# A change to a kernel

A Trainium2 kernel in Tile for eight cores. Each change is traced through the code before it is run; then its result is given, and at the end why.

## The inputs

From the reference program:

~~~python
D_MODEL = 1024
BATCH = 1
SEQ = 256
DEPTH = 2
N_MOD = 6
CONV_CH = 512
CONV_WIDTH = 31
N_HEADS = 8
HEAD_DIM = 64
ATTN_W = N_HEADS * HEAD_DIM
IDX_HEADS = 8
IDX_DIM = 32
TOPK_MAX = 256
Q_BLOCK = 128
ROPE_THETA = 10000.0
INDEX_SCALE = (IDX_DIM ** -0.5) * (IDX_HEADS ** -0.5)
N_BRANCH = 2
N_GROUPS = 4
EXPERTS_PER_GROUP = 8
N_EXPERTS = N_GROUPS * EXPERTS_PER_GROUP
TOP_K_INNER = 2
D_EXPERT = 256
EPS = 1e-6
IN_SIZES = (CONV_CH, CONV_CH, ATTN_W, HEAD_DIM, HEAD_DIM, IDX_HEADS * IDX_DIM, IDX_DIM, IDX_HEADS, N_BRANCH * D_MODEL)
N_IN = 2 * CONV_CH + ATTN_W + 2 * HEAD_DIM + IDX_HEADS * IDX_DIM + IDX_DIM + IDX_HEADS + N_BRANCH * D_MODEL
kernel_name = "hybrid_conformer_dsa_hmoe_adaln"
_drawn_inputs = setup_float32
def setup_float32(seed: int = 0) -> dict:
    key = jax.random.key(0)
    ks = jax.random.split(key, 32)
    f32 = jnp.float32
    def nrm(k, shape, scale):
        return jax.random.normal(k, shape, f32) * scale
    D = D_MODEL
    return {
        "x": nrm(ks[0], (BATCH, SEQ, D), 1.0),
        "c": nrm(ks[1], (BATCH, D), 1.0),
        "w_ada": nrm(ks[2], (DEPTH, D, N_MOD * D), 0.5 * D ** -0.5),
        "b_ada": nrm(ks[3], (DEPTH, N_MOD * D), 0.02),
        "g_norm1": 1.0 + nrm(ks[4], (DEPTH, D), 0.02),
        "w_in": nrm(ks[5], (DEPTH, D, N_IN), D ** -0.5),
        "q_norm_g": 1.0 + nrm(ks[6], (DEPTH, HEAD_DIM), 0.02),
        "k_norm_g": 1.0 + nrm(ks[7], (DEPTH, HEAD_DIM), 0.02),
        "conv_w": nrm(ks[8], (DEPTH, CONV_WIDTH, CONV_CH), CONV_WIDTH ** -0.5),
        "conv_b": nrm(ks[9], (DEPTH, CONV_CH), 0.02),
        "conv_ln_g": 1.0 + nrm(ks[10], (DEPTH, CONV_CH), 0.02),
        "conv_ln_b": nrm(ks[11], (DEPTH, CONV_CH), 0.02),
        "w_conv_out": nrm(ks[12], (DEPTH, CONV_CH, D), CONV_CH ** -0.5),
        "b_conv_out": nrm(ks[13], (DEPTH, D), 0.02),
        "w_attn_out": nrm(ks[14], (DEPTH, ATTN_W, D), ATTN_W ** -0.5),
        "w_out": nrm(ks[15], (DEPTH, D, D), D ** -0.5),
        "g_norm2": 1.0 + nrm(ks[16], (DEPTH, D), 0.02),
        "w_group": nrm(ks[17], (DEPTH, D, N_GROUPS), D ** -0.5),
        "b_group": nrm(ks[18], (DEPTH, N_GROUPS), 0.01),
        "w_router": nrm(ks[19], (DEPTH, D, N_EXPERTS), D ** -0.5),
        "b_router": nrm(ks[20], (DEPTH, N_EXPERTS), 0.01),
        "w_gate": nrm(ks[21], (DEPTH, N_EXPERTS, D, D_EXPERT), D ** -0.5),
        "w_up": nrm(ks[22], (DEPTH, N_EXPERTS, D, D_EXPERT), D ** -0.5),
        "w_down": nrm(ks[23], (DEPTH, N_EXPERTS, D_EXPERT, D), D_EXPERT ** -0.5),
    }
def setup_float32(seed=0):
    import zlib
    import numpy as np
    out = dict(_drawn_inputs(seed))
    spreads = {}
    factors = {'g_norm1': 5.105,
     'q_norm_g': 8.0,
     'k_norm_g': 8.0,
     'conv_b': 6.818,
     'conv_ln_g': 5.895,
     'conv_ln_b': 8.0,
     'b_conv_out': 8.0,
     'g_norm2': 3.167,
     'b_group': 8.0,
     'b_router': 6.659}
    for name, (base, spread) in spreads.items():
        noise = np.random.default_rng([zlib.crc32(name.encode()), seed]).standard_normal(out[name].shape)
        drawn = base * np.exp(spread * noise) if base else spread * noise
        out[name] = __import__('jax').numpy.asarray(drawn.astype(out[name].dtype))
    for name, factor in factors.items():
        out[name] = (out[name] * factor).astype(out[name].dtype)
    return out
def setup_inputs():
    return {k: jnp.asarray(v).astype(jnp.bfloat16) for k, v in setup_float32(0).items()}
~~~

## The kernel

This version passes the check below. Parts that the changes do not touch are left out, as marked.

~~~python
import numpy as np
import concourse.bass as bass
from concourse import mybir
F32 = mybir.dt.float32
BF = mybir.dt.bfloat16
F16 = mybir.dt.float16
AF = mybir.ActivationFunctionType
ALU = mybir.AluOpType
AX = mybir.AxisListType
G8 = [list(range(8))]
ALL = ("core_a", "core_b", "hbm")
BIG = 1e30
REPL = -3e38
EPS = 1e-6
def input_shard_spec():
    return {
        "x": (None, ALL, None),
        "w_ada": (None, None, ALL),
        "b_ada": (None, ALL),
# ... lines 20 to 28 left out
def _tables():
    def rope(dim):
        inv = (np.float32(10000.0) ** (-np.arange(0, dim, 2, dtype=np.float32) / np.float32(dim))).astype(np.float32)
        ang = np.arange(256, dtype=np.float32)[:, None] * inv[None, :]
        c, s = np.cos(ang).astype(np.float32).T, np.sin(ang).astype(np.float32).T
        rep = 128 // dim
        return np.tile(np.concatenate([c, c], 0), (rep, 1)), np.tile(np.concatenate([s, s], 0), (rep, 1))
    def perm(dim):
        m = np.zeros((128, 128), np.float32)
# ... lines 38 to 43 left out
    p = np.arange(128)
    c64, s64 = rope(64)
    c32, s32 = rope(32)
    ident = np.eye(128, dtype=np.float32)
    selj = (p[:, None] % 32 == np.arange(32)[None, :]).astype(np.float32)
    mask2 = (p[:, None] // 64 == np.arange(2)[None, :]).astype(np.float32)
    mask4 = (p[:, None] // 32 == np.arange(4)[None, :]).astype(np.float32)
    perm64, perm32 = perm(64), perm(32)
    dup32 = np.zeros((128, 256), np.float32)
    dup32[:32, :128] = selj.T
    dup32[:32, 128:] = np.tile(perm32[:32, :32], (1, 4))
    dup64 = np.zeros((128, 256), np.float32)
    dup64[:64, :128] = np.tile(np.eye(64), (1, 2))
    dup64[:64, 128:] = np.tile(perm64[:64, :64], (1, 2))
    hsel = np.zeros((128, 6), np.float32)
# ... lines 59 to 65 stand in the diff
    idb = np.eye(128, dtype=np.float32)
    id2 = (p[:, None] % 64 == np.arange(64)[None, :]).astype(np.float32)
    rep = np.zeros((128, 128), np.float32)
    rep[:32] = selj.T
    oh = np.zeros((128, 4, 128), np.float32)
    for e in range(4):
# ... lines 72 to 78 stand in the diff
    cf_np, own_np, causal_np, cb_np = _tables()
    cf_d = nc.inline_tensor(cf_np, name="ctab_f")
    own_d = nc.inline_tensor(own_np, name="ctab_own")
    cau_d = nc.inline_tensor(causal_np, name="ctab_causal")
    cb_d = nc.inline_tensor(cb_np, name="ctab_b")
    pid = SP.partition_id()
    from contextlib import ExitStack
    with ExitStack() as es:
        cst = es.enter_context(tc.sbuf_pool(name="cst", bufs=1))
        wp = es.enter_context(tc.sbuf_pool(name="wp", bufs=2))
        wp1 = es.enter_context(tc.sbuf_pool(name="wp1", bufs=1))
        moe = es.enter_context(tc.sbuf_pool(name="moe", bufs=4))
        act = es.enter_context(tc.sbuf_pool(name="act", bufs=1))
        ps = es.enter_context(tc.psum_pool(name="ps", bufs=4))
        psy = es.enter_context(tc.psum_pool(name="psy", bufs=1))
        es.enter_context(tc.manual_schedule(engines={mybir.EngineType.PE, mybir.EngineType.SP}))
        class Act:
            keep = {"x", "qb", "vt", "tg", "mc", "maddb", "ho", "h2", "iqb", "kia", "pT", "P"}
            def tile(self, shape, dt, name=None, tag=None, bufs=None):
                n = int(np.prod(shape[1:])) * (4 if dt == F32 else 2)
                if tag is None or tag in self.keep or n < 128:
                    return pool_a.tile(shape, dt, name=name, tag=tag or name, bufs=bufs or 1)
                cls, nb = (("r1k", 14) if n <= 1024 else ("r2k", 5) if n <= 2048 else ("r4k", 1) if tag == "dg" else ("r8k", 4))
                return pool_a.tile(shape, dt, name=name, tag=cls, bufs=nb)
        pool_a = act
        act = Act()
        def pt(shape, dt=F32, name="pst"):
            return ps.tile(shape, dt, name=name, tag="ps")
        after = [None]
        def ld(out, in_):
            d = SP.dma_start(out=out, in_=in_)
            if after[0] is not None:
                tc.add_manual_dep(d.ins, after[0].ins.name, mybir.DependencyInfo(mybir.DependencyClass.Sync, mybir.DependencyReason.DATA), reason="load window")
            return d
        crow = cst.tile([8, 128], BF, name="crow")
# ... lines 114 to 125 stand in the diff
        oh = cb[0:4, 320:832].rearrange("p (e m) -> p e m", e=4)
        w_ada = {}
        def load_ada(l):
            t = wp1.tile([128, 8, 768], BF, name="w_ada", tag="w_ada")
            for hh in range(4):
# ... lines 131 to 145 stand in the diff
        V.memset(onesb[:], 1.0)
        onesD = cst.tile([128, 128], F32, name="onesD")
        V.memset(onesD[:], 1.0 / 1024)
        onesC = cst.tile([64, 64], F32, name="onesC")
        V.memset(onesC[:], 1.0 / 512)
        ones1 = cst.tile([128, 1], F32, name="ones1")
        V.memset(ones1[:], 1.0)
        ones64 = cst.tile([64, 128], F32, name="ones64")
        V.memset(ones64[:], 1.0 / 64)
        epst = cst.tile([128, 1], F32, name="epst")
        V.memset(epst[:], EPS)
        eps64 = cst.tile([128, 1], F32, name="eps64")
        V.memset(eps64[:], 64 * EPS)
        W = {}
        wi = ins["w_in"]
        def kc(ap):
# ... lines 162 to 169 stand in the diff
            ld(ab[:, :, 0, :], kc(wi[l, :, bass.ds(pid * 64, 64)]))
            ld(ab[:, :, 1, :], kc(wi[l, :, bass.ds(pid * 64 + 512, 64)]))
            W[l].update(ab=ab)
        def load_w2(l):
            gt = wp.tile([128, 8, 2, 128], BF, name="w_gt", tag="w_gt")
            ld(gt[:, :, 0, :], kc(wi[l, :, bass.ds(pid * 128 + 1960, 128)]))
            ld(gt[:, :, 1, :], kc(wi[l, :, bass.ds(pid * 128 + 2984, 128)]))
            co = wp.tile([64, 8, 128], BF, name="w_co", tag="w_co")
            ld(co[:], ins["w_conv_out"][l, :, :].rearrange("(b p) n -> p b n", p=64))
            ao = wp.tile([128, 4, 128], BF, name="w_ao", tag="w_ao")
            ld(ao[:], kc(ins["w_attn_out"][l, :, :]))
            W[l].update(gt=gt, co=co, ao=ao)
        def load_rt(l):
            rt = wp.tile([128, 8, 36], BF, name="w_rt", tag="w_rt")
            ld(rt[:, :, 0:4], kc(ins["w_group"][l, :, :]))
            ld(rt[:, :, 4:36], kc(ins["w_router"][l, :, :]))
            W[l].update(rt=rt)
        def load_w3(l):
            wo = wp1.tile([128, 8, 1024], BF, name="w_o", tag="w_o")
            for hh in range(4):
                ld(wo[:, 2 * hh:2 * hh + 2, :], kc(ins["w_out"][l, 256 * hh:256 * hh + 256, :]))
            W[l].update(wo=wo)
        def load_e(l, e):
            g = moe.tile([128, 8, 256], BF, name="w_g", tag="w_g")
            ld(g[:], ins["w_gate"][l, e, :, :].rearrange("(c p) n -> p c n", p=128))
            u = moe.tile([128, 8, 256], BF, name="w_u", tag="w_u")
            ld(u[:], ins["w_up"][l, e, :, :].rearrange("(c p) n -> p c n", p=128))
            d = moe.tile([128, 2, 1024], BF, name="w_d", tag="w_d")
            ld(d[:], ins["w_down"][l, e, :, :].rearrange("(c p) n -> p c n", p=128))
            return g, u, d
        def xchg(out, in_, kind, pat):
            with tc.collective(replica_groups=G8, shared_outs=[out[:]], sems=1) as cc:
                (recv,) = cc.sems
                n = cc.remote_dma_broadcast_einops(out[:], in_[:], remote_sem=recv, **{kind: pat})
                return cc.wait_inc(recv, n, acquire=[out[:]])
        def rsq(dst, src, eps=epst):
            y0 = act.tile(list(dst.shape), F32, name="rsy", tag="rsy")
            S.activation(y0[:], src[:], AF.Sqrt, bias=eps[:dst.shape[0]])
            V.reciprocal(out=dst[:], in_=y0[:])
        def split(hi, lo, src):
            V.tensor_copy(out=hi, in_=src)
            V.tensor_tensor(out=lo, in0=src, in1=hi, op=ALU.subtract)
        def transposed(rows, n, nm):
            p = pt([128, n])
            PE.matmul(p[:], lhsT=rows[:], rhs=identb[0:n, 0:n], start=True, stop=True)
            col = cst.tile([128, n], F32, name=nm)
# ... lines 216 to 219 left out
        S.activation(th[:], ccol, AF.Tanh, scale=0.5)
        sc = act.tile([128, 8], F32, name="c_s")
        V.scalar_tensor_tensor(out=sc[:], in0=th[:], scalar=1.0, in1=ccol, op0=ALU.add, op1=ALU.mult)
        sc2 = act.tile([128, 8], F32, name="c_s2")
        V.tensor_scalar(out=sc2[:], in0=sc[:], scalar1=0.5, scalar2=None, op0=ALU.mult)
        chl = cst.tile([128, 8, 2], F16, name="chl")
        split(chl[:, :, 0], chl[:, :, 1], sc2[:])
        col1 = transposed(rows1, 48, "col1")
# ... lines 228 to 230 left out
        moda, modA, hgate = {}, {}, {}
        def ada(l):
            pm = pt([128, 6, 4, 2])
            for hf in range(4):
                for m in range(6):
                    for k in range(2):
                        PE.matmul(pm[:, m, hf, :], lhsT=w_ada[l][:, 2 * hf + k, 128 * m:128 * m + 128], rhs=chl[:, 2 * hf + k, :], start=k == 0, stop=k == 1)
            mo = cst.tile([128, 6], F32, name=f"modo{l}")
            V.tensor_reduce(out=mo[:], in_=pm[:].rearrange("p m a b -> p m (a b)"), axis=AX.X, op=ALU.add)
            mo2 = cst.tile([128, 6], F32, name=f"modp{l}")
            V.tensor_tensor(out=mo2[:], in0=mo[:], in1=bacol[l], op=ALU.add)
            ma = cst.tile([128, 8, 6], F32, name=f"moda{l}")
            wma = xchg(ma, mo2, "repeat", "R p f -> S p R f")
            if l == 0:
                after[0] = wma
            m = moda[l] = ma[:].rearrange("p r i -> p (r i)")
            for i, (j, g) in enumerate(((8, g1col[l]), (32, g2col[l]))):
                A = cst.tile([128, 8], F32, name=f"A{l}{i}")
                V.scalar_tensor_tensor(out=A[:], in0=m[:, j:j + 8], scalar=1.0, in1=g, op0=ALU.add, op1=ALU.mult)
                modA[(l, i)] = A
# ... lines 251 to 263 stand in the diff
                ct = cst.tile([128, 2, 32], F32, name=f"{nm}{l}")
                GP.tensor_scalar(out=ct[:], in0=own[:, 0:2, :], scalar1=col1[:, j + l:j + l + 1], scalar2=None, op0=ALU.mult)
                lst.append(ct)
        ld(cb[:, 128:], cb_d[:, 128:])
        cau = cst.tile([32, 256], F32, name="cau")
        ld(cau[:], cau_d[bass.ds(pid, 1), :, :].rearrange("o q s -> (o q) s"))
        rows2 = cst.tile([94, 128], BF, name="rows2")
        r2 = rows2[:].rearrange("r (a p) -> r a p", a=2)
        ld(r2[32:94], ins["conv_w"][:, :, :].rearrange("l r p -> (l r) p").unsqueeze(1).broadcast_to([62, 2, 64]))
        ld(r2[0:16], ins["conv_ln_g"][:, :].rearrange("l (r p) -> (l r) p", p=64).unsqueeze(1).broadcast_to([16, 2, 64]))
        ld(r2[16:32], ins["conv_ln_b"][:, :].rearrange("l (r p) -> (l r) p", p=64).unsqueeze(1).broadcast_to([16, 2, 64]))
        brow = cst.tile([1, 2, 64 + 128 + 36], BF, name="brow")
        ld(brow[:, :, 0:64], ins["conv_b"][:, :].unsqueeze(0))
        ld(brow[:, :, 64:192], ins["b_conv_out"][:, :].unsqueeze(0))
# ... lines 278 to 307 stand in the diff
                n = cc.remote_dma_broadcast_einops(hah[:], ho[:, 0], remote_sem=cc.sems[0], repeat="R p c t -> S p R c t")
                n = cc.remote_dma_broadcast_einops(hal[:], ho[:, 1], remote_sem=cc.sems[1], repeat="R p c t -> S p R c t")
                cc.wait_inc(cc.sems[0], n, acquire=[hah[:]])
                wha = cc.wait_inc(cc.sems[1], n, acquire=[hal[:]])
            if l == 0:
                after[0] = wha
                load_ab(0)
            KV = [(k, v) for v in range(2) for k in range(8)]
            HA = (hah, hal)
            def comb(p, shape, nm, **kw):
                t = act.tile(shape, F32, name=nm, tag=nm)
                lo = act.tile(shape, F32, name=nm + "l", tag=nm + "l")
                n = len(shape)
                hi_, lo_ = (p[:, :, i] if n == 3 else p[:, i] for i in range(2))
                S.copy(lo[:], lo_)
                V.tensor_tensor(out=t[:], in0=lo[:], in1=hi_, op=ALU.add)
                return t
            def mm_own(dst, c0, n):
                for k in range(8):
# ... lines 327 to 340 stand in the diff
            V.tensor_tensor(out=ic[:], in0=ikw[0:32].unsqueeze(1).broadcast_to([32, 2, 32]), in1=own[0:32, 2:4, :], op=ALU.mult)
            pik = pt([128, 32])
            for i in range(2):
                PE.matmul(pik[:], lhsT=dup32[i], rhs=ic[:, i], start=i == 0, stop=i == 1)
            V.tensor_copy(out=kvs[:, 1], in_=pik[:])
            kv0 = comb(pkv, [128, 32], "kv0")
            ks = act.tile([64, 32], F32, name="ks", tag="ks")
            S.activation(ks[:], kv0[0:64], AF.Square)
            kc2 = act.tile([64, 2, 32], F32, name="kc2", tag="kc2")
            V.tensor_tensor(out=kc2[:], in0=kv0[0:64].unsqueeze(1).broadcast_to([64, 2, 32]), in1=ctk[l][0:64], op=ALU.mult)
            pkn = pt([128, 32])
            PE.matmul(pkn[:], lhsT=ones64[:], rhs=ks[:], start=True, stop=True)
            kr = act.tile([128, 32], F32, name="kr", tag="kr")
            rsq(kr, pkn)
            pkr = pt([128, 32])
            for i in range(2):
                PE.matmul(pkr[:], lhsT=dup64[i], rhs=kc2[:, i], start=i == 0, stop=i == 1)
# ... lines 358 to 381 stand in the diff
                V.tensor_tensor(out=iqc[:, i], in0=iq0[:], in1=own[:, 2 + i, :].unsqueeze(1).broadcast_to([128, 2, 32]), op=ALU.mult)
            piqr = pt([128, 2, 32])
            for i, pm_ in enumerate((ident, perm32)):
                PE.matmul(piqr[:], lhsT=pm_, rhs=iqc[:, i], start=i == 0, stop=i == 1)
            iqb = act.tile([128, 2, 4, 32], F32, name="iqb", tag="iqb")
            for t in range(2):
                V.tensor_tensor(out=iqb[:, t], in0=piqr[:, t].unsqueeze(1).broadcast_to([128, 4, 32]), in1=mask4.unsqueeze(2).broadcast_to([128, 4, 32]), op=ALU.mult)
            iwm = act.tile([40, 4, 32], F32, name="iwm", tag="iwm")
            V.tensor_tensor(out=iwm[32:40], in0=ikw[32:40].unsqueeze(1).broadcast_to([8, 4, 32]), in1=hj.unsqueeze(2).broadcast_to([8, 4, 32]), op=ALU.mult)
            piw = pt([128, 2])
            PE.matmul(piw[:], lhsT=iwm[32:40].rearrange("p j q -> p (j q)"), rhs=ht, start=True, stop=True)
            iw = act.tile([128, 2], F32, name="iw", tag="iw")
            V.tensor_copy(out=iw[:], in_=piw[:])
# ... lines 395 to 409 stand in the diff
                V.tensor_tensor(out=qc[:, i], in0=q0[:], in1=ctq[l][:, i].unsqueeze(1).broadcast_to([128, 4, 32]), op=ALU.mult)
            qsb = act.tile([128, 4, 2, 32], F32, name="qsb", tag="qsb")
            for e in range(2):
                S.activation(qsb[:, :, e], q0[:], AF.Square, scale=mask2[:, e:e + 1])
            pqr = pt([128, 4, 32])
            for i, pm_ in enumerate((ident, perm64)):
                PE.matmul(pqr[:], lhsT=pm_, rhs=qc[:, i], start=i == 0, stop=i == 1)
            qb = act.tile([128, 4, 2, 32], F32, name="qb", tag="qb")
            for e in range(2):
                V.tensor_scalar(out=qb[:, :, e, :], in0=pqr[:], scalar1=mask2[:, e:e + 1], scalar2=None, op0=ALU.mult)
            pqn = pt([128, 2])
            for t in range(2):
                PE.matmul(pqn[:, t:t + 1], lhsT=qsb[:, 2 * t:2 * t + 2].rearrange("p a e q -> p (a e q)"), rhs=ones1[:], start=True, stop=True)
            qsc = act.tile([128, 2], F32, name="qsc", tag="qsc")
# ... lines 424 to 464 stand in the diff
                PE.matmul(pc[:], lhsT=dgs[l][:, i, :], rhs=gh[:, i:i + 256], start=False, stop=i == 30)
            cy = act.tile([64, 256], F32, name="cy", tag="cy")
            S.copy(cy[:], pc[:])
            ca = act.tile([64, 8, 32], F32, name="ca", tag="ca")
            wca = xchg(ca, cy, "rearrange", "R p (S t) -> S p R t")
            if l == 0:
                after[0] = wca
                load_w3(0)
            pg = psy.tile([128, 2, 256], F32, name="pg", tag="yp2")
            tg = act.tile([128, 2, 256], F32, name="tg", tag="tg")
            def gate(g):
                for k, v in KV:
# ... lines 477 to 482 stand in the diff
            mu = act.tile([64, 32], F32, name="mu", tag="mu")
            S.copy(mu[:], pmu[:])
            xc = act.tile([64, 8, 32], F32, name="xc", tag="xc")
# ... lines 486 to 493 stand in the diff
            for t in range(2):
                mx = act.tile([128, 1], F32, name="mx", tag="mx", bufs=2)
                V.tensor_reduce(out=mx[:], in_=pS[:, t], axis=AX.X, op=ALU.max)
                nmx = act.tile([128, 1], F32, name="nmx", tag="nmx", bufs=2)
                V.tensor_tensor(out=nmx[:], in0=mx[:], in1=nqsc[:, t:t + 1], op=ALU.mult)
                S.activation(P[:, t, :], pS[:, t], AF.Exp, bias=nmx[:], scale=qsc[:, t:t + 1], accum_out=sm[:, t:t + 1])
                ri = act.tile([128, 1], F32, name="ri", tag="ri", bufs=2)
                V.reciprocal(out=ri[:], in_=sm[:, t:t + 1])
                V.tensor_scalar(out=dgi[:, t, :], in0=ident, scalar1=ri[:], scalar2=None, op0=ALU.mult)
            pvr = pt([64, 32])
# ... lines 504 to 506 left out
            rsq(crs, pvr)
            xg = act.tile([64, 8, 32], F32, name="xg", tag="xg")
            GP.tensor_tensor(out=xg[:], in0=xc[:], in1=lnh[:, 8 * l:8 * l + 8].unsqueeze(2).broadcast_to([64, 8, 32]), op=ALU.mult)
            xn = act.tile([64, 8, 32], F32, name="xn", tag="xn")
            GP.tensor_tensor(out=xn[:], in0=xg[:], in1=crs[:].unsqueeze(1).broadcast_to([64, 8, 32]), op=ALU.mult)
            GP.tensor_tensor(out=xn[:], in0=xn[:], in1=lnh[:, 16 + 8 * l:24 + 8 * l].unsqueeze(2).broadcast_to([64, 8, 32]), op=ALU.add)
            xt = act.tile([64, 8, 32], F32, name="xt", tag="xt")
            S.activation(xt[:], xn[:], AF.Tanh)
            cz = act.tile([64, 8, 32], F32, name="cz", tag="cz")
            V.scalar_tensor_tensor(out=cz[:], in0=xt[:], scalar=1.0, in1=xn[:], op0=ALU.add, op1=ALU.mult)
            czh = act.tile([64, 2, 8, 32], F16, name="czh", tag="czh")
            S.copy(czh[:, 0], cz[:])
            V.tensor_tensor(out=czh[:, 1], in0=cz[:], in1=czh[:, 0], op=ALU.subtract)
            cza = act.tile([64, 8, 2, 8, 32], F16, name="cza", tag="cza")
            wcz = xchg(cza, czh, "repeat", "R p h b t -> S p R h b t")
            pT = act.tile([128, 2, 256], F32, name="pT", tag="pT")
            for u in range(2):
                pp = pt([128, 256])
# ... lines 525 to 528 left out
                else:
                    S.copy(pT[:, u, :], pp[:])
            po = pt([128, 4, 32])
            pTv = pT[:].rearrange("p u (a e q) -> p u a e q", e=2, q=32)
            for e in range(2):
                for u in range(2):
                    PE.matmul(po[64 * e:64 * e + 64], lhsT=vt[:, u, :], rhs=pTv[:, u, :, e, :], start=u == 0, stop=u == 1)
            oh_ = act.tile([128, 2, 4, 32], F16, name="oh_", tag="oh_")
# ... lines 537 to 543 stand in the diff
                for v in range(2):
                    PE.matmul(pyc[:], lhsT=w["co"][:, b, :], rhs=cza[:, :, v, b, :], start=False, stop=(b, v) == (7, 1))
            mc = act.tile([128, 256], F32, name="mc", tag="mc")
            V.scalar_tensor_tensor(out=mc[:], in0=tg[:, 0, :], scalar=1.0, in1=pyc[:], op0=ALU.add, op1=ALU.mult)
            pya = pt([128, 256])
            for b in range(4):
                for v in range(2):
                    PE.matmul(pya[:], lhsT=w["ao"][:, b, :], rhs=oa[:, :, v, b, :], start=(b, v) == (0, 0), stop=(b, v) == (3, 1))
            ma = act.tile([128, 256], F32, name="ma", tag="ma")
            V.scalar_tensor_tensor(out=ma[:], in0=tg[:, 1, :], scalar=1.0, in1=pya[:], op0=ALU.add, op1=ALU.mult)
            V.tensor_tensor(out=ma[:], in0=ma[:], in1=mc[:], op=ALU.add)
            mh = act.tile([128, 8, 2, 32], F16, name="mh", tag="mh")
            mav = ma[:].rearrange("p (s t) -> p s t", t=32)
            split(mh[:, :, 0, :], mh[:, :, 1, :], mav)
            mo = act.tile([128, 8, 2, 32], F16, name="mo", tag="mo")
            wmo = xchg(mo, mh, "rearrange", "R p S v t -> S p R v t")
            after[0] = wmo
# ... lines 561 to 564 left out
            x1 = act.tile([128, 8, 32], F32, name="x1", tag="x", bufs=2)
            for hf in range(2):
                cs = slice(4 * hf, 4 * hf + 4)
                pw = pt([128, 4, 2, 32])
# ... lines 569 to 571 left out
                dx = act.tile([128, 4, 32], F32, name="dx", tag="dx", bufs=2)
                S.copy(dx[:], pw[:, :, 1])
                V.tensor_tensor(out=dx[:], in0=dx[:], in1=pw[:, :, 0], op=ALU.add)
                V.tensor_tensor(out=dx[:], in0=dx[:], in1=hgate[l][:, cs].unsqueeze(2).broadcast_to([128, 4, 32]), op=ALU.mult)
                V.tensor_tensor(out=x1[:, cs], in0=x[:, cs], in1=dx[:], op=ALU.add)
            h2 = norm_h(x1, l, 1, "h2")
            NV = 2 if l == 0 else 1
            h2a = act.tile([128, 8, NV, 8, 32], F16, name="h2a", tag="ha")
            h2s = h2[:] if NV == 2 else h2[:, 0:1]
            with tc.collective(replica_groups=G8, shared_outs=[h2a[:]], sems=1) as cc:
                (recv,) = cc.sems
                n = cc.remote_dma_broadcast_einops(h2a[:], h2s, remote_sem=recv, repeat="R p h c t -> S p R h c t")
                wh2 = cc.wait_inc(recv, n, acquire=[h2a[:]])
# ... lines 585 to 594 left out
            pr = pt([32, 36])
# ... lines 596 to 639 left out
            def up(e):
# ... lines 641 to 659 left out
                hh = act.tile([128, 2, 256], F16, name="hh", tag="hh", bufs=2)
# ... lines 661 to 685 left out
            for i in range(4):
                dst = yo[:, :, 2 * i:2 * i + 2, :]
                src = yp[i][:].rearrange("p c (s t) -> p s c t", t=32)
# ... lines 689 to 708 left out
        SP.dma_start(out=outs[0][0, :, :].rearrange("(r p) f -> p r f", p=32), in_=xa[:])
~~~

## The check

Each version is built for the chip and then run in the instruction-level simulator with its race detector on. The run must end, and the outputs must be finite and agree with the reference within bounds. A version can fail by a data race, a semaphore race, a deadlock, NaN or inf, wrong values, a read of memory that it has not written, or a refusal by the build. The simulator fills memory that was never written with NaN and refuses most reads of bytes that still belong to an earlier tile. Tile gives a tile its slot at its first write; tiles of one tag take their slots in the order in which the code first writes them, while other ready work may be reordered; a deadlock over slots is found when the kernel is built.

## Change 1, to the kernel above

~~~diff
--- before.py
+++ after.py
@@ -59,7 +59,7 @@
     for h in range(8):
         hsel[32 + h, h % 4] = 1.0
         hsel[32 + h, 4 + h // 4] = 1.0
-    cf = np.concatenate([ident, perm64, perm32, dup32, dup64, selj, mask2, mask4, hsel], 1)
+    cf = np.concatenate([perm64, perm32, dup32, dup64, selj, mask2, mask4, hsel], 1)
     own = np.stack([c64, s64, c32, s32], 1).reshape(128, 4, 8, 32).transpose(2, 0, 1, 3).copy()
     t = np.arange(256)
     causal = np.where(t[None, :] <= t[:, None], 0.0, -BIG).astype(np.float32).reshape(8, 32, 256)
@@ -72,7 +72,7 @@
         oh[e, e] = 1.0
     cb = np.concatenate([idb, id2, rep, oh.reshape(128, 512)], 1)
     import ml_dtypes
-    return cf.astype(np.float32), own.astype(np.float32), causal, cb.astype(ml_dtypes.bfloat16)
+    return cf.astype(ml_dtypes.bfloat16), own.astype(np.float32), causal, cb.astype(ml_dtypes.bfloat16)
 def kernel(tc, ins, outs):
     nc = tc.nc
     V, S, PE, GP, SP = nc.vector, nc.scalar, nc.tensor, nc.gpsimd, nc.sync
@@ -114,12 +114,6 @@
         SP.dma_start(out=crow[:], in_=ins["c"][0, :].rearrange("(r p) -> r p", p=128))
         cb = cst.tile([128, cb_np.shape[1]], BF, name="cb")
         SP.dma_start(out=cb[:, 0:128], in_=cb_d[:, 0:128])
-        rows1 = cst.tile([48, 128], BF, name="rows1")
-        SP.dma_start(out=rows1[44:48, :].rearrange("l (a p) -> l a p", a=2)[0:2], in_=ins["q_norm_g"][:, :].unsqueeze(1).broadcast_to([2, 2, 64]))
-        SP.dma_start(out=rows1[46:48, :].rearrange("l (a p) -> l a p", a=2), in_=ins["k_norm_g"][:, :].unsqueeze(1).broadcast_to([2, 2, 64]))
-        SP.dma_start(out=rows1[0:16, :], in_=ins["g_norm1"][:, :].rearrange("l (r p) -> (l r) p", p=128))
-        SP.dma_start(out=rows1[16:32, :], in_=ins["g_norm2"][:, :].rearrange("l (r p) -> (l r) p", p=128))
-        SP.dma_start(out=rows1[32:44, :], in_=ins["b_ada"][:, :].rearrange("l (r p) -> (l r) p", p=128))
         identb = cb[:, 0:128]
         id2 = cb[:, 128:192]
         rep = cb[0:32, 192:320]
@@ -131,15 +125,26 @@
                 ld(t[:, 2 * hh:2 * hh + 2, :], ins["w_ada"][l, 256 * hh:256 * hh + 256, :].rearrange("(c p) n -> p c n", p=128))
             w_ada[l] = t
         load_ada(0)
+        rows1 = cst.tile([48, 128], BF, name="rows1")
+        SP.dma_start(out=rows1[44:48, :].rearrange("l (a p) -> l a p", a=2)[0:2], in_=ins["q_norm_g"][:, :].unsqueeze(1).broadcast_to([2, 2, 64]))
+        SP.dma_start(out=rows1[46:48, :].rearrange("l (a p) -> l a p", a=2), in_=ins["k_norm_g"][:, :].unsqueeze(1).broadcast_to([2, 2, 64]))
+        SP.dma_start(out=rows1[0:16, :], in_=ins["g_norm1"][:, :].rearrange("l (r p) -> (l r) p", p=128))
+        SP.dma_start(out=rows1[16:32, :], in_=ins["g_norm2"][:, :].rearrange("l (r p) -> (l r) p", p=128))
+        SP.dma_start(out=rows1[32:44, :], in_=ins["b_ada"][:, :].rearrange("l (r p) -> (l r) p", p=128))
         xrow = cst.tile([32, 1024], BF, name="xrow")
         SP.dma_start(out=xrow[:], in_=ins["x"][0, :, :])
+        cfb = wp1.tile([128, cf_np.shape[1]], BF, name="cfb", tag="w_o")
+        SP.dma_start(out=cfb[:], in_=cf_d[:, :])
         cf = cst.tile([128, cf_np.shape[1]], F32, name="cf")
-        SP.dma_start(out=cf[:], in_=cf_d[:, :])
-        ident, perm64, perm32 = (cf[:, 128 * i:128 * i + 128] for i in range(3))
-        dup32 = [cf[0:32, 384 + 128 * i:512 + 128 * i] for i in range(2)]
-        dup64 = [cf[0:64, 640 + 128 * i:768 + 128 * i] for i in range(2)]
-        selj, mask2, mask4 = cf[:, 896:928], cf[:, 928:930], cf[:, 930:934]
-        hj, ht = cf[32:40, 934:938], cf[32:40, 938:940]
+        V.tensor_copy(out=cf[:], in_=cfb[:])
+        idf = cst.tile([128, 128], F32, name="idf")
+        V.tensor_copy(out=idf[:], in_=identb)
+        ident = idf[:]
+        perm64, perm32 = (cf[:, 128 * i:128 * i + 128] for i in range(2))
+        dup32 = [cf[0:32, 256 + 128 * i:384 + 128 * i] for i in range(2)]
+        dup64 = [cf[0:64, 512 + 128 * i:640 + 128 * i] for i in range(2)]
+        selj, mask2, mask4 = cf[:, 768:800], cf[:, 800:802], cf[:, 802:806]
+        hj, ht = cf[32:40, 806:810], cf[32:40, 810:812]
         own = cst.tile([128, 4, 32], F32, name="own")
         SP.dma_start(out=own[:], in_=own_d[bass.ds(pid, 1), :, :, :].rearrange("o p a t -> p (o a) t"))
         onesb = cst.tile([1, 256], BF, name="onesb")
@@ -162,8 +167,10 @@
             return ap.rearrange("(c p) n -> p c n", p=128)
         def load_w1(l):
             qkvi = wp1.tile([128, 8, 936], BF, name="w_qkvi", tag="w_qkvi")
-            for hh in range(4):
-                ld(qkvi[:, 2 * hh:2 * hh + 2, :], kc(wi[l, 256 * hh:256 * hh + 256, 1024:1960]))
+            for hh in range(2):
+                ld(qkvi[:, 4 * hh:4 * hh + 4, 512:936], kc(wi[l, 512 * hh:512 * hh + 512, 1536:1960]))
+            for hh in range(2):
+                ld(qkvi[:, 4 * hh:4 * hh + 4, 0:512], kc(wi[l, 512 * hh:512 * hh + 512, 1024:1536]))
             W[l] = dict(qkvi=qkvi)
         def load_ab(l):
             ab = wp.tile([128, 8, 2, 64], BF, name="w_ab", tag="w_ab")
@@ -251,13 +258,40 @@
             hg = cst.tile([128, 8], F32, name=f"hg{l}")
             V.tensor_scalar(out=hg[:], in0=m[:, 16:24], scalar1=0.5, scalar2=None, op0=ALU.mult)
             hgate[l] = hg
+        def norm_h(x, l, i, nm):
+            if (l, i) != (0, 0):
+                A, sh = modA[(l, i)], moda[l][:, 24 * i:24 * i + 8]
+            sq = act.tile([128, 8, 32], F32, name="sq", tag="sq")
+            S.activation(sq[:], x[:], AF.Square)
+            xA = act.tile([128, 8, 32], F32, name="xA", tag="xA")
+            if (l, i) != (0, 0):
+                V.tensor_tensor(out=xA[:], in0=x[:], in1=A[:].unsqueeze(2).broadcast_to([128, 8, 32]), op=ALU.mult)
+            rd = act.tile([128, 32], F32, name="rd", tag="rd")
+            V.tensor_reduce(out=rd[:], in_=sq[:].rearrange("p c t -> p t c"), axis=AX.X, op=ALU.add)
+            pr = pt([128, 32])
+            PE.matmul(pr[:], lhsT=onesD[:], rhs=rd[:], start=True, stop=True)
+            rs = act.tile([128, 32], F32, name="rs", tag="rs")
+            rsq(rs, pr)
+            if (l, i) == (0, 0):
+                ada(0)
+                load_w1(0)
+                A, sh = modA[(l, i)], moda[l][:, 24 * i:24 * i + 8]
+                V.tensor_tensor(out=xA[:], in0=x[:], in1=A[:].unsqueeze(2).broadcast_to([128, 8, 32]), op=ALU.mult)
+            t2 = act.tile([128, 8, 32], F32, name="t2", tag="t2")
+            V.tensor_tensor(out=t2[:], in0=xA[:], in1=rs[:].unsqueeze(1).broadcast_to([128, 8, 32]), op=ALU.mult)
+            ho = act.tile([128, 2, 8, 32], F16, name=nm, tag=nm)
+            shb = sh.unsqueeze(2).broadcast_to([128, 8, 32])
+            V.tensor_tensor(out=ho[:, 0], in0=t2[:], in1=shb, op=ALU.add)
+            t3 = act.tile([128, 8, 32], F32, name="t3", tag="t3")
+            V.tensor_tensor(out=t3[:], in0=t2[:], in1=shb, op=ALU.add)
+            V.tensor_tensor(out=ho[:, 1], in0=t3[:], in1=ho[:, 0], op=ALU.subtract)
+            return ho
         px = pt([128, 8, 32])
         for c in range(8):
             PE.matmul(px[:, c, :], lhsT=xrow[:, 128 * c:128 * c + 128], rhs=identb[0:32, 0:32], start=True, stop=True)
         x = act.tile([128, 8, 32], F32, name="x", tag="x", bufs=2)
         V.tensor_copy(out=x[:], in_=px[:])
-        ada(0)
-        load_w1(0)
+        ho = norm_h(x, 0, 0, "ho")
         ctq, ctk = [], []
         for l in range(2):
             for lst, nm, j in ((ctq, "ctq", 44), (ctk, "ctk", 46)):
@@ -278,30 +312,10 @@
         ld(brow[:, :, 192:196], ins["b_group"][:, :].unsqueeze(0))
         ld(brow[:, :, 196:228], ins["b_router"][:, :].unsqueeze(0))
         exq = {}
-        def norm_h(x, l, i, nm):
-            A, sh = modA[(l, i)], moda[l][:, 24 * i:24 * i + 8]
-            sq = act.tile([128, 8, 32], F32, name="sq", tag="sq")
-            S.activation(sq[:], x[:], AF.Square)
-            xA = act.tile([128, 8, 32], F32, name="xA", tag="xA")
-            V.tensor_tensor(out=xA[:], in0=x[:], in1=A[:].unsqueeze(2).broadcast_to([128, 8, 32]), op=ALU.mult)
-            rd = act.tile([128, 32], F32, name="rd", tag="rd")
-            V.tensor_reduce(out=rd[:], in_=sq[:].rearrange("p c t -> p t c"), axis=AX.X, op=ALU.add)
-            pr = pt([128, 32])
-            PE.matmul(pr[:], lhsT=onesD[:], rhs=rd[:], start=True, stop=True)
-            rs = act.tile([128, 32], F32, name="rs", tag="rs")
-            rsq(rs, pr)
-            t2 = act.tile([128, 8, 32], F32, name="t2", tag="t2")
-            V.tensor_tensor(out=t2[:], in0=xA[:], in1=rs[:].unsqueeze(1).broadcast_to([128, 8, 32]), op=ALU.mult)
-            ho = act.tile([128, 2, 8, 32], F16, name=nm, tag=nm)
-            shb = sh.unsqueeze(2).broadcast_to([128, 8, 32])
-            V.tensor_tensor(out=ho[:, 0], in0=t2[:], in1=shb, op=ALU.add)
-            t3 = act.tile([128, 8, 32], F32, name="t3", tag="t3")
-            V.tensor_tensor(out=t3[:], in0=t2[:], in1=shb, op=ALU.add)
-            V.tensor_tensor(out=ho[:, 1], in0=t3[:], in1=ho[:, 0], op=ALU.subtract)
-            return ho
         for l in range(2):
             w = W[l]
-            ho = norm_h(x, l, 0, "ho")
+            if l > 0:
+                ho = norm_h(x, l, 0, "ho")
             hah = act.tile([128, 8, 8, 32], F16, name="hah", tag="hah")
             hal = act.tile([128, 8, 8, 32], F16, name="hal", tag="hal")
             with tc.collective(replica_groups=G8, shared_outs=[hah[:], hal[:]], sems=2) as cc:
@@ -327,14 +341,11 @@
                     PE.matmul(dst, lhsT=w["qkvi"][:, k, c0:c0 + n], rhs=ho[:, :, k, :], start=k == 0, stop=k == 7)
             pikw = pt([40, 2, 32])
             mm_own(pikw[:], 896, 40)
+            pkv = pt([128, 2, 32])
+            mm_own(pkv[:], 512, 128)
             piq = pt([128, 2, 2, 32])
             for m in range(2):
                 mm_own(piq[:, m], 640 + 128 * m, 128)
-            pkv = pt([128, 2, 32])
-            mm_own(pkv[:], 512, 128)
-            pq = pt([128, 4, 2, 32])
-            for m in range(4):
-                mm_own(pq[:, m], 128 * m, 128)
             kvs = act.tile([128, 2, 32], F32, name="kvs", tag="kvs")
             ikw = comb(pikw, [40, 32], "ikw")
             ic = act.tile([32, 2, 32], F32, name="ic", tag="ic")
@@ -358,24 +369,6 @@
             V.tensor_tensor(out=kvs[:, 0], in0=pkr[:], in1=kr[:], op=ALU.mult)
             kia = act.tile([128, 8, 2, 32], F32, name="kia", tag="kia")
             wki = xchg(kia, kvs, "repeat", "R p f t -> S p R f t")
-            if l == 0:
-                after[0] = wki
-                load_w2(0)
-                load_rt(0)
-                caub = cst.tile([32, 256], BF, name="caub")
-                GP.tensor_copy(out=caub[:], in_=cau[:])
-                p2 = pt([128, 94])
-                PE.matmul(p2[:], lhsT=rows2[:], rhs=identb[0:94, 0:94], start=True, stop=True)
-                col2b = cst.tile([128, 62], BF, name="col2b")
-                S.mul(col2b[:], p2[:, 32:94], 0.5)
-                lnh = cst.tile([64, 32], F32, name="lnh")
-                S.mul(lnh[:], p2[0:64, 0:32], 0.5)
-                dgs = []
-                for i in range(2):
-                    dg = cst.tile([128, 31, 64], BF, name=f"dg{i}")
-                    GP.tensor_tensor(out=dg[:], in0=id2.unsqueeze(1).broadcast_to([128, 31, 64]),
-                                     in1=col2b[:, 31 * i:31 * i + 31].unsqueeze(2).broadcast_to([128, 31, 64]), op=ALU.mult)
-                    dgs.append(dg)
             iq0 = comb(piq, [128, 2, 32], "iq0")
             iqc = act.tile([128, 2, 2, 32], F32, name="iqc", tag="iqc")
             for i in range(2):
@@ -395,15 +388,40 @@
             selw = act.tile([128, 2, 32], F32, name="selw", tag="selw")
             for t in range(2):
                 V.tensor_scalar(out=selw[:, t], in0=selj, scalar1=iw[:, t:t + 1], scalar2=None, op0=ALU.mult)
-            pvo = pt([32, 64])
-            PE.matmul(pvo[:], lhsT=kv0[64:128], rhs=ident[64:128, 64:128], start=True, stop=True)
-            vo = act.tile([32, 64], F32, name="vo", tag="vo")
-            S.copy(vo[:], pvo[:])
-            vt = act.tile([128, 2, 64], F32, name="vt", tag="vt")
-            with tc.collective(replica_groups=G8, shared_outs=[vt[:]], sems=1) as cc:
-                (recv,) = cc.sems
-                n = cc.remote_dma_broadcast_einops(vt[:], vo[:], remote_sem=recv, repeat="R (p u) d -> S (R p) u d", sizes=dict(u=2))
-                cc.wait_inc(recv, n, acquire=[vt[:]])
+            pq = psy.tile([128, 4, 2, 32], F32, name="pq", tag="yp3")
+            for m in range(4):
+                mm_own(pq[:, m], 128 * m, 128)
+            psc = psy.tile([32, 256], F32, name="psc", tag="yp1")
+            PE.matmul(psc[:], lhsT=ident[0:32, 0:32], rhs=cau[:], start=True, stop=False)
+            rel = act.tile([128, 2, 256], F32, name="rel", tag="rel")
+            for t in range(2):
+                prl = pt([128, 256])
+                PE.matmul(prl[:], lhsT=iqb[:, t].rearrange("p j q -> p (j q)"), rhs=kia[:, :, 1, :], start=True, stop=True)
+                if t == 0:
+                    S.activation(rel[:, t, :], prl[:], AF.Relu)
+                else:
+                    V.tensor_scalar(out=rel[:, t, :], in0=prl[:], scalar1=0.0, scalar2=None, op0=ALU.max)
+            for t in range(2):
+                PE.matmul(psc[:], lhsT=selw[:, t], rhs=rel[:, t, :], start=False, stop=t == 1)
+            wk = act.tile([32, 256], F32, name="wk", tag="wk")
+            for it in range(8):
+                m8 = act.tile([32, 8], F32, name="m8", tag="m8", bufs=2)
+                src = psc if it == 0 else wk
+                V.max(out=m8[:], in_=src[:])
+                V.match_replace(out=wk[:], in_to_replace=m8[:], in_values=src[:], imm_value=REPL)
+            maddb = act.tile([32, 256], BF, name="maddb", tag="maddb")
+            V.tensor_scalar(out=maddb[:], in0=wk[:], scalar1=REPL, scalar2=-BIG, op0=ALU.not_equal, op1=ALU.mult)
+            pab = pt([128, 256])
+            for k, v in KV:
+                PE.matmul(pab[:], lhsT=w["ab"][:, k].rearrange("p a n -> p (a n)"), rhs=HA[v][:, :, k, :], start=(k, v) == (0, 0), stop=(k, v) == (7, 1))
+            tb = act.tile([64, 256], F32, name="tb", tag="tb")
+            S.activation(tb[:], pab[64:128, :], AF.Tanh, scale=0.5)
+            glu = act.tile([64, 256], F32, name="glu", tag="glu")
+            V.scalar_tensor_tensor(out=glu[:], in0=tb[:], scalar=1.0, in1=pab[0:64, :], op0=ALU.add, op1=ALU.mult)
+            gh = act.tile([128, 286], F16, name="gh", tag="gh")
+            V.memset(gh[:, 0:30], 0.0)
+            S.copy(gh[0:64, 30:286], glu[:])
+            V.tensor_tensor(out=gh[64:128, 30:286], in0=glu[:], in1=gh[0:64, 30:286], op=ALU.subtract)
             q0 = comb(pq, [128, 4, 32], "q0")
             qc = act.tile([128, 2, 4, 32], F32, name="qc", tag="qc")
             for i in range(2):
@@ -424,41 +442,37 @@
             rsq(qsc, pqn, eps64)
             nqsc = act.tile([128, 2], F32, name="nqsc", tag="nqsc")
             V.tensor_scalar(out=nqsc[:], in0=qsc[:], scalar1=-1.0, scalar2=None, op0=ALU.mult)
-            psc = psy.tile([32, 256], F32, name="psc", tag="yp1")
-            PE.matmul(psc[:], lhsT=ident[0:32, 0:32], rhs=cau[:], start=True, stop=False)
-            pab = pt([128, 256])
-            for k, v in KV:
-                PE.matmul(pab[:], lhsT=w["ab"][:, k].rearrange("p a n -> p (a n)"), rhs=HA[v][:, :, k, :], start=(k, v) == (0, 0), stop=(k, v) == (7, 1))
-            tb = act.tile([64, 256], F32, name="tb", tag="tb")
-            S.activation(tb[:], pab[64:128, :], AF.Tanh, scale=0.5)
-            glu = act.tile([64, 256], F32, name="glu", tag="glu")
-            V.scalar_tensor_tensor(out=glu[:], in0=tb[:], scalar=1.0, in1=pab[0:64, :], op0=ALU.add, op1=ALU.mult)
-            gh = act.tile([128, 286], F16, name="gh", tag="gh")
-            V.memset(gh[:, 0:30], 0.0)
-            S.copy(gh[0:64, 30:286], glu[:])
-            V.tensor_tensor(out=gh[64:128, 30:286], in0=glu[:], in1=gh[0:64, 30:286], op=ALU.subtract)
-            rel = act.tile([128, 2, 256], F32, name="rel", tag="rel")
-            for t in range(2):
-                prl = pt([128, 256])
-                PE.matmul(prl[:], lhsT=iqb[:, t].rearrange("p j q -> p (j q)"), rhs=kia[:, :, 1, :], start=True, stop=True)
-                if t == 0:
-                    S.activation(rel[:, t, :], prl[:], AF.Relu)
-                else:
-                    V.tensor_scalar(out=rel[:, t, :], in0=prl[:], scalar1=0.0, scalar2=None, op0=ALU.max)
-            for t in range(2):
-                PE.matmul(psc[:], lhsT=selw[:, t], rhs=rel[:, t, :], start=False, stop=t == 1)
+            pvo = pt([32, 64])
+            PE.matmul(pvo[:], lhsT=kv0[64:128], rhs=ident[64:128, 64:128], start=True, stop=True)
+            vo = act.tile([32, 64], F32, name="vo", tag="vo")
+            S.copy(vo[:], pvo[:])
+            vt = act.tile([128, 2, 64], F32, name="vt", tag="vt")
+            with tc.collective(replica_groups=G8, shared_outs=[vt[:]], sems=1) as cc:
+                (recv,) = cc.sems
+                n = cc.remote_dma_broadcast_einops(vt[:], vo[:], remote_sem=recv, repeat="R (p u) d -> S (R p) u d", sizes=dict(u=2))
+                cc.wait_inc(recv, n, acquire=[vt[:]])
+            if l == 0:
+                after[0] = wki
+                load_w2(0)
+                load_rt(0)
+                caub = cst.tile([32, 256], BF, name="caub")
+                GP.tensor_copy(out=caub[:], in_=cau[:])
+                p2 = pt([128, 94])
+                PE.matmul(p2[:], lhsT=rows2[:], rhs=identb[0:94, 0:94], start=True, stop=True)
+                col2b = cst.tile([128, 62], BF, name="col2b")
+                S.mul(col2b[:], p2[:, 32:94], 0.5)
+                lnh = cst.tile([64, 32], F32, name="lnh")
+                S.mul(lnh[:], p2[0:64, 0:32], 0.5)
+                dgs = []
+                for i in range(2):
+                    dg = cst.tile([128, 31, 64], BF, name=f"dg{i}")
+                    GP.tensor_tensor(out=dg[:], in0=id2.unsqueeze(1).broadcast_to([128, 31, 64]),
+                                     in1=col2b[:, 31 * i:31 * i + 31].unsqueeze(2).broadcast_to([128, 31, 64]), op=ALU.mult)
+                    dgs.append(dg)
             pS = psy.tile([128, 2, 256], F32, name="pS", tag="yp0")
             for t in range(2):
                 PE.matmul(pS[:, t], lhsT=qb[:, 2 * t:2 * t + 2].rearrange("p a e q -> p (a e q)"), rhs=kia[:, :, 0, :], start=t == 0, stop=False, skip_group_check=True)
                 PE.matmul(pS[:, t], lhsT=rep, rhs=caub[:], start=False, stop=False, skip_group_check=True)
-            wk = act.tile([32, 256], F32, name="wk", tag="wk")
-            for it in range(8):
-                m8 = act.tile([32, 8], F32, name="m8", tag="m8", bufs=2)
-                src = psc if it == 0 else wk
-                V.max(out=m8[:], in_=src[:])
-                V.match_replace(out=wk[:], in_to_replace=m8[:], in_values=src[:], imm_value=REPL)
-            maddb = act.tile([32, 256], BF, name="maddb", tag="maddb")
-            V.tensor_scalar(out=maddb[:], in0=wk[:], scalar1=REPL, scalar2=-BIG, op0=ALU.not_equal, op1=ALU.mult)
             pc = pt([64, 256])
             PE.matmul(pc[:], lhsT=brow[:, l, 0:64], rhs=onesb[:], start=True, stop=False)
             for i in range(31):
@@ -477,6 +491,8 @@
                     PE.matmul(pg[:, g, :], lhsT=w["gt"][:, k, g, :], rhs=HA[v][:, :, k, :], start=(k, v) == (0, 0), stop=(k, v) == (7, 1))
                 S.activation(tg[:, g], pg[:, g], AF.Tanh, scale=0.5)
             gate(0)
+            for t in range(2):
+                PE.matmul(pS[:, t], lhsT=rep, rhs=maddb[:], start=False, stop=t == 1, skip_group_check=True)
             pmu = pt([64, 32])
             for r in range(8):
                 PE.matmul(pmu[:], lhsT=onesC[:], rhs=ca[:, r], start=r == 0, stop=r == 7)
@@ -486,8 +502,7 @@
             GP.tensor_tensor(out=xc[:], in0=ca[:], in1=mu[:].unsqueeze(1).broadcast_to([64, 8, 32]), op=ALU.subtract)
             xq = act.tile([64, 8, 32], F32, name="xq", tag="xq")
             S.activation(xq[:], xc[:], AF.Square)
-            for t in range(2):
-                PE.matmul(pS[:, t], lhsT=rep, rhs=maddb[:], start=False, stop=t == 1, skip_group_check=True)
+            gate(1)
             P = act.tile([128, 2, 256], F32, name="P", tag="P")
             sm = act.tile([128, 2], F32, name="sm", tag="sm")
             dgi = act.tile([128, 2, 128], F32, name="dgi", tag="dgi")
@@ -537,7 +552,6 @@
             split(oh_[:, 0], oh_[:, 1], po[:])
             oa = act.tile([128, 8, 2, 4, 32], F16, name="oa", tag="oa")
             xchg(oa, oh_, "repeat", "R p v h q -> S p R v h q")
-            gate(1)
             pyc = psy.tile([128, 256], F32, name="pyc", tag="yp3")
             PE.matmul(pyc[:], lhsT=brow[:, l, 64:192], rhs=onesb[:], start=True, stop=False)
             for b in range(8):
~~~

### Trace

1. The hunks in order.
- `_tables`: `cf` loses `ident` and becomes bfloat16.
- Loads: `rows1` moves after `load_ada(0)`. New `cfb` (pool `wp1`, tag `w_o`), `cf` filled by a copy, new `idf`, column slices shifted.
- `load_w1`: four row loads become two by two (row halves, column halves).
- `norm_h` moves up, and for (0, 0) calls `ada(0)` and `load_w1(0)` inside. The loop skips `norm_h` at l = 0.
- `piq` and `pkv` swap. `pq` moves from the `ps` ring to `psy` tag `yp3`, after `selw`.
- The `psc`, `rel`, top-k, `maddb` and `pab`/`gh` work moves before `q0`. `pvo`/`vt` and the l == 0 setup move after `nqsc`.
- The `maddb` matmuls into `pS` move before `pmu`. `gate(1)` moves before the softmax.

2. Does bfloat16 lose constants? The printed parts of `cf` are 0/1 masks (`selj`, `mask2`, `mask4`, `hsel[...] = 1.0`) and tiles of permutations. The body of `perm` is left out; a signed permutation of 0 and ±1 is exact in bfloat16. The cosine tables are in `own`, which stays float32. Widths are 128+128+256+256+32+2+4+6 = 812. Offsets: perm64 0, perm32 128, dup32 256, dup64 512, selj 768, mask2 800, mask4 802, hsel 806. The new slices read `256 + 128*i`, `512 + 128*i`, `768:800`, `800:802`, `802:806`, `806:810` and `810:812`. All agree.

3. Who writes `cf` and `ident`? `V.tensor_copy(out=cf[:], in_=cfb[:])` covers 812 columns, after a DMA of all of `cfb`. `idf` copies `identb`, which is `cb[:, 0:128]`, loaded before. Both are SBUF to SBUF with a dtype conversion by the Vector engine, which is legal. Uses such as `ident[0:32, 0:32]` slice an access pattern as before.

4. Does `cfb` clash with the output weights? Tag `w_o` has one slot, sized by the 8 x 1024 tile (16384 bytes); `cfb` needs 1624. `cfb` is written first and released by the copy into `cf`. The later `load_w3(0)` write waits for that copy, which depends only on an earlier SP load. No cycle and no growth; `cf` loses 512 bytes and `idf` adds 512.

5. `rows1` is filled before `col1 = transposed(rows1, 48, "col1")`, which comes after these hunks. Rows 0-15, 16-31, 32-43, 44-45 and 46-47 are all written.

6. `load_w1`, hh = 0: chunks 0-3, rows 0-511. hh = 1: chunks 4-7, rows 512-1023. Columns 512:936 (424) take 1536:1960 (424); 0:512 take 1024:1536. The whole 8 x 936 tile is covered with the old mapping (tile column j is weight column 1024 + j).

7. Early `norm_h`. At (0, 0): `sq`, `rd`, the `pr` matmul, `rs`, then `ada(0)`, then `modA[(0, 0)]` and `moda[0][:, 0:8]` are read after `ada` has stored them. `xA` is first written after that, and read only by `t2`. `onesD`, `epst`, `moda` and `modA` stand above. PE order is `px`, `pr`, then the 48 matmuls of `pm`. `pr` needs `x` from `xrow` and the SP load of it precedes `load_w1(0)`, so SP's wait for `wma` closes no loop. The body `ho` is the same tile used in the loop at l = 0; l = 1 calls `norm_h` afresh.

8. The `ps` ring, four slots, PE in program order: pikw, pkv, piq, pik, pkn, pkr, piqr, piw, prl, prl, pab, pqr, pqn, pvo, p2, pc. `pik` is the fourth and needs only `ic`. `pkn` is the fifth and can take the slot of `pikw`, free after `ikw`; that of `pkv` is free after `kv0`, and those of `piq` and `pik` once `iq0` and `kvs` have read them. Each release hangs on Vector or Scalar reads of earlier products. `pab` follows the reads of earlier tiles. No slot waits on a later matmul.

9. `pq` in `yp3`: 4 x 2 x 32 x 4 = 1024 bytes, one bank. Its four groups run one after another, so each `start` clears bits of finished groups only, and data stay. Its readers are the two halves in `comb(pq, ...)`. Next in the tag is `pyc`, whose matmuls come later than `pqr`, which depends on `q0`. `ho` and `w["qkvi"]` are still live, since these matmuls read them; the next layer's `ho` write and `load_w1(1)` come later.

10. Slots of `r1k` (14). First writes run: ikwl, ikw, ic, kvs, kv0l, kv0, ks, kc2, rsy, kr, iq0l, iq0, iqc, iwm, selw, wk, tb, glu, gh, q0l, q0, qc, qsb, vo. The new lifetime is `kv0`, sixth, now read last by `pvo`, after `pqn`. Would `q0l`, the twentieth, wait for `kv0`? In a strict rotation it would take exactly that slot, and `pvo` waits behind `pqn`, which needs `qsb`, so it would be a cycle. But Tile gives slots from a free pool, so any released one serves. At `q0l`, only `kv0` and `gh` cannot be released yet: `ikw` ends at `iwm`, `selw` ends at the `psc` matmuls, `wk` at `maddb`, `tb` at `glu` and `glu` at `gh`. Twelve slots can come free. The suspicion closes on that allocator rule.

11. `wk` must be written before `tb`: it needs `psc`, from `selw`, `rel`, `iqb` and `kia`, all before `pab` on PE. `rel` alone is in `r2k` here. `psc` reads `cau`, loaded before the loop. The Vector `max` reads `psc` after the stop at t == 1, by Tile's dependency.

12. Collectives: the order is still `kia`, `vt`, `ca`, `cza`, `oa` on every core. The `vt` send now needs `pvo` after `pqn`, and nothing before it needs `vt`; its reader is `po`. `after[0] = wki` comes later but no `ld` stands between, so the load window is the same. `caub`, `lnh` and `dgs` are still built before the `pS` and `pc` matmuls of l = 0 and remain for l = 1.

13. `pS`: t = 0 with `start=True` clears the bank's bits, then rep x caub adds, and t = 1 overwrites its clear columns, then adds. The `maddb` pair follows `gate(0)`; the last has `stop`. `maddb` was written far above. No other group enters `yp0` while `pS` accumulates, so nothing clears those bits.

14. `gate(1)` writes `pg[:, 1]` in the bank that Scalar reads for `tg[:, 0]`. The Trainium skill's PSUM page makes same-bank access of two engines an error; Tile serializes it within a tensor. The start of group 1 clears bits of group 0 only after that group ended. `hah` and `hal` are released earlier than before, which only eases `r8k`.

15. Weighing: arithmetic, coverage and column maps are unchanged in value. The riskiest access is the late read of `kv0` by `pvo`, closed by slots from a free pool with far fewer than 14 pinned tiles. Should the builder rotate slots strictly, a deadlock would come first, but the described allocator does not. The forecast is a pass.

Verdict before the run: it passes the check (chance of passing: 83 in 100).

### Result

The version passed the check.

## Why change 1 passed

A near version was refused by the build:

~~~text
ValueError: Not enough space for pool "act" with 74.90625 kb per partition, max_allocated=0 in MemoryType.SB. There was 73.75 kb per partition left
Pool allocated at kernel.py:101
~~~

From that version to this one:

~~~diff
--- before.py
+++ after.py
@@ -134,5 +134,5 @@
         xrow = cst.tile([32, 1024], BF, name="xrow")
         SP.dma_start(out=xrow[:], in_=ins["x"][0, :, :])
-        cfb = cst.tile([128, cf_np.shape[1]], BF, name="cfb")
+        cfb = wp1.tile([128, cf_np.shape[1]], BF, name="cfb", tag="w_o")
         SP.dma_start(out=cfb[:], in_=cf_d[:, :])
         cf = cst.tile([128, cf_np.shape[1]], F32, name="cf")
~~~

The tightest place is SBUF space. The near version held `cfb` in pool `cst` as its own tile: 812 bfloat16 columns, 1624 bytes per partition. The message says pool "act" needed 74.90625 kb with 73.75 kb left, a shortfall of 1.15625 kb, or 1184 bytes. The only differing line is the `cfb` allocation.

In the passing version it reads `wp1.tile(..., name="cfb", tag="w_o")`. The rule comes from the Tile description: tiles of one tag share slots sized to the largest. `w_o` is already 8 x 1024 bfloat16, 16384 bytes, so `cfb` adds nothing. Removing 1624 bytes covers the 1184, with about 440 to spare before padding. The rest of the table change is neutral: `cf` falls from 940 to 812 float32 columns (512 bytes less) and `idf` adds 512.

Sharing is safe in time. `V.tensor_copy(out=cf[:], in_=cfb[:])` is the only reader of `cfb`, and it needs only the preceding load. `load_w3(0)` writes the slot much later, after `wca`, and Tile makes that write wait for the copy. No cycle forms.

The moved PE and Vector work also keeps its operands written before use, as the simulator run agrees. A run on a chip is not run.

The trace in hindsight. The forecast was right. Step 4 decided it: "`cfb` needs 1624" bytes inside a 16384-byte slot, with the `cf` and `idf` sizes cancelling. Recounted, those numbers hold, as do the 812 columns, the 48 matmuls of `pm`, and `q0l` as twentieth with `kv0` sixth.

Step 2 rested on the left-out body of `perm`; the pass settles that bfloat16 constants stay within the check. Step 10 rested on the free-pool description of slots; the clean build shows no slot deadlock. Step 4 did not add up the total, so it could not see that a separate `cfb` would be refused.

To carry over. When a change adds a staging tile to a nearly full SBUF, check whether it has its own slot or borrows the slot of a larger tile under the same tag, and that its last reader does not depend on the slot's next writer.
